# A change to a kernel

A Trainium2 kernel in raw Bass. Each change is traced through the code before it is run; then its result is given, and at the end why.

## The inputs

From the reference program:

~~~python
D_MODEL = 1024
BATCH = 1
SEQ = 256
DEPTH = 2
N_MIXERS = 3
N_HEADS = 8
HEAD_DIM = D_MODEL // N_HEADS
ROT_DIM = HEAD_DIM // 4
ROPE_THETA = 500000.0
MOBA_BLOCK = 256
MOBA_TOPK = 3
Q_CHUNK = 16
POOL_WINDOWS = (2, 4, 8, 16)
N_POOL_GROUPS = len(POOL_WINDOWS)
POOL_GROUP_DIM = D_MODEL // N_POOL_GROUPS
CONV_WIDTH = 3
D_FF = 4 * D_MODEL
NORM_EPS = 1e-6
NEG_INF = -1e30
DEPTH_2 = 1
N_MEM = 256
SSD_EXPAND = 2
D_INNER = SSD_EXPAND * D_MODEL
SSD_HEAD_DIM = 64
SSD_HEADS = D_INNER // SSD_HEAD_DIM
SSD_GROUPS = 4
SSD_STATE = 128
CONV_WIDTH_2 = 4
SSD_CHUNK = 128
XBC_DIM = D_INNER + 2 * SSD_GROUPS * SSD_STATE
MLA_HEADS = 16
QK_NOPE_DIM = 64
QK_ROPE_DIM = 32
QK_HEAD_DIM = QK_NOPE_DIM + QK_ROPE_DIM
V_HEAD_DIM = 64
Q_LORA_RANK = 384
KV_LORA_RANK = 256
ROPE_THETA_2 = 10000.0
Q_BLOCK = 128
XA_HEADS = 4
XA_HEAD_DIM = D_MODEL // XA_HEADS
N_EXPERT_GROUPS = 4
EXPERTS_PER_GROUP = 8
N_EXPERTS = N_EXPERT_GROUPS * EXPERTS_PER_GROUP
TOP_K = 2
D_EXPERT = 256
def setup_inputs(seed=0):
    out = dict(first_inputs(seed))
    for name, value in second_inputs(seed + 1).items():
        if name != "x":
            out[name + "_2"] = value
    return out
def setup_inputs(seed=0):
    import zlib
    import numpy as np
    out = dict(_drawn_inputs(seed))
    spreads = {}
    factors = {'conv_b_2': 2.972,
     'ssd_norm_2': 3.568,
     'q_a_norm_2': 5.51,
     'kv_a_norm_2': 8.0,
     'norm_xattn_2': 8.0,
     'norm_mem_2': 8.0,
     'norm_moe_2': 3.189,
     'b_router_group_2': 6.037,
     'b_router_expert_2': 7.08,
     'norm_final_2': 2.809}
    for name, (base, spread) in spreads.items():
        noise = np.random.default_rng([zlib.crc32(name.encode()), seed]).standard_normal(out[name].shape)
        drawn = base * np.exp(spread * noise) if base else spread * noise
        out[name] = jnp.asarray(drawn.astype(out[name].dtype))
    for name, factor in factors.items():
        out[name] = (out[name] * factor).astype(out[name].dtype)
    return out
~~~

## The kernel

This version passes the check below. Parts that the changes do not touch are left out, as marked.

~~~python
import math
from contextlib import ExitStack
import numpy as np
import concourse.bass as bass
from concourse import mybir
F32 = mybir.dt.float32
F32R = mybir.dt.float32r
BF16 = mybir.dt.bfloat16
I32 = mybir.dt.int32
ALU = mybir.AluOpType
ACT = mybir.ActivationFunctionType
AX_X = mybir.AxisListType.X
P = 128
TOK = 256
TB = TOK // P
D = 1024
KT = D // P
EPS = 1e-6
NEG = -1e30
H1 = 8
ROT = 32
DFF = 4096
FC = DFF // TOK
# ... lines 24 to 31 left out
MH, QK, NOPE, VH = 16, 96, 64, 64
# ... lines 33 to 37 left out
O_Z, O_XBC, O_DT = 0, DIN, DIN + XBC
# ... lines 39 to 41 left out
O_GS = O_KR + ROT
# ... lines 43 to 71 left out
A_MERGE, A_QH, A_KH, A_VH = 2048, 4096, 8192, 18432
A_XQ, A_XK, A_XV, A_MEM, A_MIN = 0, 2048, 4096, 8192, 10240
# ... lines 74 to 78 left out
M_UNITS, M_RAW, M_COLS, M_END = 0, 4096, 12288, 20480
# ... lines 80 to 121 left out
class Counts:
    def __init__(self):
        self.loads, self.fills, self.split, self.ordinal = {}, {}, [], {}
# ... lines 125 to 127 left out
    def load(self, key, freed_by=None, kind=None):
# ... lines 129 to 140 left out
    def done(self, key, halves=2):
        return 2 * self.ordinal[key] + halves
    def fill_each(self, stage, n, banks, units=None):
        for j in range(n):
            self.fill(banks[j % len(banks)], stage, j, units=units(j) if units else None)
# ... lines 146 to 155 left out
    def mlp(self, i):
        self.fill(2, "norm", 2 * i + 1)
        stage = f"mlp{i}"
# ... lines 159 to 165 left out
def plan():
# ... lines 167 to 197 left out
        for stage, first in (("z", 16), ("gates", 24)):
# ... lines 199 to 214 left out
    for j in range(4):
        c.fill(j % 2, "qh", j, units=c.done(("qb", j)))
        c.fill(4 + j % 2, "qr", j, units=c.done(("qb", j), 1))
    for j in range(2):
# ... lines 219 to 225 stand in the diff
    c.attention(LATENT)
    for j in range(4):
        c.load(("mout", j), kind="cols")
    c.fill_each("mout", 4, (0, 1, 6, 7), lambda j: c.done(("mout", j)))
    for j in range(4):
        c.load(("wo2", j), kind="cols")
    c.fill_each("wo2", 4, (4, 5), lambda j: c.done(("wo2", j)))
    c.fill_each("memT", 4, (0, 1, 2, 3))
    c.fill(0, "norm", 8)
    c.fill(0, "norm", 14)
    for stage, j in CROSSED_CHUNKS:
        c.load((stage, j), kind="k" if stage == "xkv" and j >= 4 else "cols")
# ... lines 238 to 256 left out
def build_two_blocks(nc, a, out):
    c = plan()
    W, FILL, SPLIT = c.loads, c.fills, c.split
    with ExitStack() as ctx:
# ... lines 261 to 284 left out
        rope_a = sb("rope_a", [P, 2, TOK])
# ... lines 286 to 299 left out
        with nc.sbuf_tensor("arena", [P, ARENA], F32) as arena:
# ... lines 301 to 303 left out
        with nc.sbuf_tensor("expert_cols", [P, M_END - M_COLS], F32R) as moe_cols:
# ... lines 305 to 311 left out
        xh = x_parts[:, 0:KT * TOK].rearrange("p (k t) -> p k t", k=KT)
        xl = x_parts[:, KT * TOK:].rearrange("p (k t) -> p k t", k=KT)
# ... lines 314 to 331 left out
        merged = at(A_MERGE, KT, TOK)
# ... lines 333 to 353 left out
        qh = at(A_QH, MH, TOK)
        kh = at(A_KH, MH, TOK)
        vh = at(A_VH, TB, D)
# ... lines 357 to 360 left out
        mem_in = at(A_MIN, TB, D)
        UNIT_ORDER = units_in_order()
# ... lines 363 to 392 left out
        before = cb_sb[:, 0:P]
        before_bits, ones_bits = (cb_sb[:, P + 64 * i:P + 64 * (i + 1)].bitcast(BF16) for i in range(2))
        mask_bits = kpe[:, 192:224].bitcast(BF16).rearrange("p (b e) -> p b e", b=TB)
        full = [sem(f"full{b}") for b in range(8)]
        made = [sem(f"made{b}") for b in range(8)]
        w_in = [sem(f"w_in{s}") for s in range(SLOTS)]
        s = {n: sem(n) for n in (
            "const_in", "rows_in", "x_in", "mem_in", "band_in", "pos_in", "par_in", "router_in", "zeros_set",
            "gain_in", "final_in", "back_in0", "back_in1", "unit_high", "unit_low", "unit_used", "scaled_x", "x_squared", "half_mean", "root_done",
            "rstd_ready", "masks_ready", "cleared", "nat_high", "nat_low", "sort_ready", "sorted_full", "sorted_high",
# ... lines 403 to 409 stand in the diff
            "folded", "fold_step", "acum_high", "acum_low", "row_ready",
            "conv_first", "col_ready", "y_scaled", "dve_both", "xt_ready", "xh_ready", "out_stored", "rt_sub",
            "rt_exp", "dt_u", "dt_e", "angle", "sines")}
        pair_in = [sem(f"pair_in{i}") for i in range(3)]
# ... lines 414 to 422 left out
        NORM = {
# ... lines 424 to 430 left out
            6: (qa, 3, "q_a_norm_2", 0, qa, None),
            7: (ckv, 2, "kv_a_norm_2", 0, ckv, None),
            14: (x, KT, "norm_xattn_2", 0, None, "wo2"),
        }
# ... lines 435 to 441 stand in the diff
        PIECES = {n: [(0, NORM[n][1])] if n in (6, 7) else [(k, k + 2) for k in range(0, NORM[n][1], 2)]
                  for n in NORM_ORDER if n != "merged"}
        SQ_NO, XN_NO, total, pieces = {}, {}, 0, 0
        for n in NORM_ORDER:
            XN_NO[n], SQ_NO[n] = total, pieces
            total += KT if n == "merged" else NORM[n][1]
            pieces += len(PIECES.get(n, ()))
        FOLDED = [1, 3, 8, 14]
        def norms_before(n):
            return [m for m in SPLIT_NORMS if m != "merged"].index(n)
# ... lines 452 to 474 left out
        def half_views(n, half):
            key, kind = SPLIT[n]
            slot = W[key][0]
            stage, j = key
# ... lines 479 to 493 left out
        def half_pieces(n, half):
            stage = SPLIT[n][0][0]
            _, src, high, low = half_views(n, half)
# ... lines 497 to 509 left out
        def _(sp):
            def rows_of(w, n):
                return w.rearrange("(k p) n -> p k n", p=P)[:, :, n]
            def wait_free(freed):
# ... lines 514 to 517 left out
                else:
                    b, _, n, _ = FILL[freed]
                    sp.wait_ge(full[b], n)
# ... lines 521 to 547 left out
            sp.dma_start(router_w[:, :, 0:EG], rows_of(a["w_router_group_2"][0], slice(0, EG))).then_inc(s["router_in"], 16)
            sp.dma_start(router_w[:, :, EG:], rows_of(a["w_router_expert_2"][0], slice(0, NE))).then_inc(s["router_in"], 16)
# ... lines 550 to 553 left out
            def mlp_loads(i):
                up = a["mlp_w_up"][i].rearrange("(k p) (c n) -> c p k n", p=P, n=TOK)
                down = a["mlp_w_down"][i].rearrange("(c k p) n -> c p k n", p=P, k=2)
                stage = f"mlp{i}"
                def up_down(it, n, parts=(0, 1), first=False):
                    for half in parts:
                        n0 = (2 * n - 1 + half) if n else 0
                        slot, _, freed = W[stage, n0]
                        if first:
                            wait_free(freed)
                        else:
                            sp.wait_ge(s["lo_ready"], it * 16 + 2 * (c.ordinal[stage, n0] - 3))
# ... lines 566 to 575 left out
                slot, _, freed = W[stage, 2 * FC - 1]
# ... lines 577 to 583 left out
            for j, (c0, n) in enumerate(((O_DT, SH + P), (O_QA + P, 2 * P), (O_KV, KLR), (O_KR, ROT))):
                load("win", j, rows_of(wi, slice(c0, c0 + n)), n)
            for j in WIN_ORDER[4:]:
                stage, first = ((O_XBC, 4), (O_Z, 16), (O_GS, 24))[j // 8 - 1 if j >= 16 else 0]
                at_column = stage + (j - first) * TOK
                load("win", j, rows_of(wi, slice(at_column, at_column + TOK)), TOK)
            for j in range(4):
                load("qb", j, rows_of(a["w_q_b_2"][0], slice(j * 4 * QK, (j + 1) * 4 * QK)), 4 * QK)
            for j in range(2):
                load("kvb", j, rows_of(a["w_kv_b_2"][0], slice(j * D, (j + 1) * D)), D)
            so = a["w_ssd_out_2"][0].rearrange("(c k p) n -> c p k n", p=P, k=2)
            for j in range(8):
                load("sout", j, so[j], D)
# ... lines 597 to 606 stand in the diff
            sp.dma_start(gain_pk[:], a["norm_moe_2"].rearrange("o (p k) -> p (o k)", p=P)).then_inc(s["gain_in"], 16)
            sp.dma_start(iota_row, a["consts"][:, C_N:]).then_inc(s["gain_in"], 16)
            wg, wu, wd = (a[name][0].rearrange("e (p k) n -> e p (k n)", p=P)
                          for name in ("w_exp_gate_2", "w_exp_up_2", "w_exp_down_2"))
            def which(n):
                if n < NE:
                    return slice(n, n + 1)
# ... lines 614 to 625 left out
            sp.wait_ge(s["units_done"], c.done(("xkv", 7)))
# ... lines 627 to 649 left out
        def _(pe):
            def open_bank(*key):
                b, n, _, _ = FILL[key]
                if n > 1:
                    pe.wait_ge(made[b], n - 1)
                return b
            def wait_made(*key):
                b, n, _, _ = FILL[key]
                pe.wait_ge(made[b], n)
            def weights(stage, j, k, n):
                slot, no, _ = W[stage, j]
                pe.wait_ge(w_in[slot], 16 * no)
                return ring[:, slot, 0:k * n].rearrange("p (k n) -> p k n", k=k)
            def norm_sum(n, squares=sq):
                tiles = NORM[n][1]
                b = open_bank("norm", n)
                for piece, (k0, k1) in enumerate(PIECES[n]):
                    pe.wait_ge(s["sq_ready"], SQ_NO[n] + piece + 1)
                    for k in range(k0, k1):
                        mm = pe.matmul(bank(b)[:, 0:TOK], ones, squares[:, k, :], start=(k == 0), stop=(k == tiles - 1))
                mm.then_inc(full[b], 1)
            def folded_sum(n, squares):
                b = open_bank("norm", n)
                pe.wait_ge(s["folded"], FOLDED.index(n) + 1)
                pe.matmul(bank(b)[:, 0:TOK], ones, squares[:, 0, :], start=True, stop=True).then_inc(full[b], 1)
            def column_of_row(*key):
# ... lines 676 to 680 left out
                mm.then_inc(full[b], 1)
# ... lines 682 to 688 left out
            def project(stage, j, key, src, parts=BOTH, n=TOK):
                b = open_bank(*key)
                w = weights(stage, j, KT, n)
                product(b, w, src, KT, parts).then_inc(full[b], 1)
# ... lines 693 to 696 left out
            def split_half(n, half, shift=0):
                _, _, high, low = half_views(n, half)
                pe.wait_ge(s["lo_ready"], shift + (2 * n + half + 1))
                return high, low
            def project_split(n, b, xn_from=None, shift=0, parts=(xh, xl), head_of=None):
                for m in range(2):
                    high, low = split_half(n, m, shift)
                    width = high.shape[2]
                    for k in range(KT):
                        if xn_from is not None and m == 0:
                            pe.wait_ge(s["xn_ready"], xn_from + k + 1)
                        if head_of is not None and m == 0:
                            wait_made("O", head_of(k))
                        mm = three(bank2(b)[0:width, m, :], high[:, k, :], low[:, k, :], parts[0][:, k, :],
                                   parts[1][:, k, :], k == 0, k == KT - 1)
                    mm.then_inc(s["units_done"], 1)
            def project_split_natural(n, b, parts=(xh, xl)):
                for half in range(2):
# ... lines 715 to 721 left out
                    mm.then_inc(s["units_done"], 1)
            def attention(at, scores, values, key_blocks, meanwhile=None):
                for i in range(at.heads + at.o_lag):
                    if i < at.heads:
                        b = open_bank("S", at.first + i)
                        scores(i, b).then_inc(full[b], 1)
                    n = i - at.t_lag
                    if 0 <= n < at.heads:
                        b = open_bank("T", at.first + n)
                        pe.wait_ge(s["p_ready"], P_NO[at] + (n + 1) * (1 if at.shared else 2))
# ... lines 732 to 735 left out
                        mm.then_inc(full[b], 1)
# ... lines 737 to 739 left out
                    if n >= 0:
# ... lines 741 to 744 left out
                        if n % at.pair == at.pair - 1:
                            mm.then_inc(full[b], 1)
            CAUSAL = ((0, 0), (P, P), (2 * P, 2 * P))
            CROSS = ((0, 0), (P, 2 * P), (2 * P, P), (3 * P, 3 * P))
            def mlp(i):
                stage = f"mlp{i}"
# ... lines 751 to 757 left out
                def down(it, n, last=False):
                    pe.wait_ge(s["hid_ready"], it * 4 + (FC * i + n + 1))
# ... lines 760 to 839 left out
            for half in range(2):
# ... lines 841 to 851 left out
                if half == 0:
# ... lines 853 to 858 left out
                    mm.then_inc(full[b], 1)
            pe.wait_ge(s["band_in"], 16)
            for g in range(4):
# ... lines 862 to 868 left out
                mm.then_inc(full[b], 1)
            mlp(1)
            banks = [open_bank("norm", n) for n in (4, 5)]
            for piece in range(KT // 2):
                for i, squares in enumerate((sq, sq_late)):
                    pe.wait_ge(s["sq_ready"], SQ_NO[5] + 2 * piece + i + 1)
                    for k in (2 * piece, 2 * piece + 1):
                        mm = pe.matmul(bank(banks[i])[:, 0:TOK], ones, squares[:, k, :], start=(k == 0), stop=(k == KT - 1))
                    if piece == KT // 2 - 1:
                        mm.then_inc(full[banks[i]], 1)
# ... lines 879 to 890 left out
            mm.then_inc(full[b], 1)
# ... lines 892 to 895 left out
            for g in range(NG):
                def decays(q):
# ... lines 898 to 902 left out
                    mm.then_inc(full[b], 1)
                def products():
# ... lines 905 to 912 left out
                    mm.then_inc(full[b], 1)
                    b = open_bank("bn", g)
                    pe.transpose(bank(b)[:, 0:P], xbc[:, ZT + g, 0:P], ident).then_inc(full[b], 1)
                def turn_inputs():
                    for ch in range(TB):
# ... lines 918 to 920 left out
                        mm.then_inc(full[b], 1)
                    decays(2)
                    decays(3)
                def state():
# ... lines 925 to 927 left out
                    pe.matmul(bank(b), bn_nat, xw, start=True, stop=True).then_inc(full[b], 1)
# ... lines 929 to 949 left out
                for half in range(2):
# ... lines 951 to 959 left out
                    mm.then_inc(full[b], 1)
            def ssd_out(i):
                if i < 16:
# ... lines 963 to 976 left out
                    mm.then_inc(s["units_done"], 1)
            pe.wait_ge(s["latent_low"], 1)
            for j in range(4):
                n = c.ordinal["qb", j]
                b, br = open_bank("qh", j), open_bank("qr", j)
                def no_rope(half):
                    _, high, low = half_pieces(n, half)[0]
# ... lines 984 to 993 left out
                mm.then_inc(s["units_done"], 1)
                no_rope(1).then_inc(s["units_done"], 1)
# ... lines 996 to 998 left out
            for part in range(4):
# ... lines 1000 to 1002 left out
                for tb in range(TB):
                    t = slice(tb * P, (tb + 1) * P)
                    key = ("vh", part // 2 * 2 + tb)
                    b = FILL[key][0] if part % 2 else open_bank(*key)
                    for k in range(2):
                        mm = three(bank2(b)[:, part % 2, :], xh[:, 3 + k, t], xl[:, 3 + k, t], high[:, k, 1], low[:, k, 1],
                                   k == 0, k == 1)
                    if part % 2:
                        mm.then_inc(full[b], 1)
                b = open_bank("kh", part)
                for m in range(2):
                    for k in range(2):
                        mc = slice(m * P, (m + 1) * P)
# ... lines 1016 to 1033 stand in the diff
                if j == 2:
                    pe.wait_ge(s["mem_in"], 16)
                    for i in range(4):
                        b = open_bank("memT", i)
                        for m in range(2):
                            for tb in range(TB):
                                mm = pe.transpose(bank2(b)[:, m, tb * P:(tb + 1) * P],
# ... lines 1041 to 1047 stand in the diff
            for j in range(4):
                project_split(c.ordinal["xkv", j], open_bank("xk", j), XN_NO[8] if j == 0 else None, parts=memory)
                if j == 1:
                    folded_sum(14, sq)
            def values_of(j):
                project_split_natural(c.ordinal["xkv", 4 + j], open_bank("xv", j), memory)
            def queries(j):
                project_split(c.ordinal["xq", j], open_bank("xq", j), XN_NO[14] if j == 0 else None)
# ... lines 1056 to 1078 left out
            def turn_x(j):
                wait_made("xo", j)
                for k in (2 * j, 2 * j + 1):
                    for tb in range(TB):
# ... lines 1083 to 1085 left out
                        if k % 4 == 3:
                            mm.then_inc(full[b], 1)
            def add_logits(j):
# ... lines 1089 to 1095 left out
                if j == KT // 2 - 1:
                    mm.then_inc(full[b], 1)
# ... lines 1098 to 1114 left out
            pe.matmul(bank(b)[:, 2 * NE:3 * NE], ones_bits, mask_bits[:, 1, :], start=False, stop=True,
                      skip_group_check=True).then_inc(full[b], 1)
# ... lines 1117 to 1142 left out
            def gate_up(n, units):
# ... lines 1144 to 1148 left out
                for u in units:
                    i, _, high, low = unit_views(n, u)
# ... lines 1151 to 1166 left out
            def down(n):
# ... lines 1168 to 1170 left out
                for k in range(2):
                    i, _, high, low = unit_views(n, 4 + k)
# ... lines 1173 to 1190 left out
        def _(act):
            def wait_full(*key):
                b, _, n, by_units = FILL[key]
                act.wait_ge(s["units_done"] if by_units else full[b], n)
                return b
            def wait_made(*key):
                b, n, _, _ = FILL[key]
                act.wait_ge(made[b], n)
            fed = [0]
            def high_half(n, half, it=0, body=0):
                slot, no, _ = W[SPLIT[n][0]]
# ... lines 1202 to 1204 left out
                if u >= UNITS:
                    act.wait_ge(s["units_done"], it * (2 * body) + (u - UNITS + 1))
                for src, high, _ in half_pieces(n, half):
                    ins = act.activation(high, src, ACT.Copy)
                ins.then_inc(s["hi_ready"], 1)
            def feed(halves=1):
                for _ in range(min(halves, 2 * len(SPLIT) - fed[0])):
                    high_half(fed[0] // 2, fed[0] % 2)
                    fed[0] += 1
# ... lines 1214 to 1224 stand in the diff
                        act.wait_ge(s["xt_ready"], KT * norms_before(n) + k + 1)
                    act.activation(PARTS.get(n, (xh, xl))[0][:, k, :], place[:, k, :], ACT.Copy,
                                   scale=0.5 if n == "merged" else 1.0).then_inc(s["xh_ready"], 1)
            def column_scaled(dst, *key):
# ... lines 1229 to 1232 left out
            def squares_late(n, halves):
                feed(halves)
                norm_parts(n)
                for j in range(KT // 2):
                    act.activation(sq_late[:, 2 * j:2 * j + 2, :], x[:, 2 * j:2 * j + 2, :],
                                   ACT.Square).then_inc(s["sq_ready"], 1)
            def squares(n, only=None):
                src, _, _, _, _, after = NORM[n]
                for j, (k0, k1) in enumerate(PIECES[n]):
# ... lines 1242 to 1253 left out
                    act.activation(sq[:, first + k0:first + k1, :], src[:, k0:k1, :],
                                   ACT.Square).then_inc(s["sq_ready"], 1)
            def root(n):
                b = wait_full("norm", n)
                if XN_NO[n]:
                    act.wait_ge(s["xn_ready"], XN_NO[n])
# ... lines 1260 to 1270 left out
            def attention(at, segments, high, meanwhile=None):
                prob, probT = PROB[at], PROB_T[at]
                for i in range(at.heads + at.o_lag):
                    if i < at.heads:
                        n = at.first + i
                        act.wait_ge(s["att_max"], 2 * (n + 1))
                        for e, (c0, c1) in enumerate(segments):
                            act.activation(prob[:, i % at.bufs, c0:c1], prob[:, i % at.bufs, c0:c1], ACT.Exp,
                                           bias=smax[:, n % 3, e:e + 1],
                                           accum_out=ssum[:, n % 3, e:e + 1]).then_inc(s["exp_done"], 1)
                    n = i - at.t_lag
                    if 0 <= n < at.heads:
                        if n >= at.t_bufs:
                            wait_full("O", at.lead(n - at.t_bufs))
# ... lines 1285 to 1294 left out
                    if n >= 0 and n % at.pair == at.pair - 1:
                        b = wait_full("O", at.lead(n))
# ... lines 1297 to 1307 left out
            def rope1_back(p):
                act.wait_ge(s["roped"], p + 1)
                for q in range(2):
                    j = 2 * p + q
                    act.activation(qk[0:ROT, 2 * j:2 * j + 2, :], rope_raw[q * ROT:(q + 1) * ROT, p % 2],
                                   ACT.Copy).then_inc(s["rope_done"], 1)
            for j in range(8):
# ... lines 1315 to 1318 left out
                if j >= 4 and j % 2 == 0:
                    act.wait_ge(s["rope_done"], j - 2)
# ... lines 1321 to 1339 left out
            def mlp_hidden(i):
                u, first = FILL[f"mlp{i}", "first"]
                def step(it, n, last=False):
# ... lines 1343 to 1346 left out
                    act.wait_ge(s["units_done"], it * 16 + 2 * (first + (2 * n - 1 if n else 0)) + 2)
# ... lines 1348 to 1378 left out
            for j in range(KT // 2):
                wait_made("mlp1y", j)
                act.activation(sq[:, 2 * j:2 * j + 2, :], x[:, 2 * j:2 * j + 2, :], ACT.Square).then_inc(s["sq_ready"], 1)
                for k in (2 * j, 2 * j + 1):
                    ins = act.activation(sq_late[:, k, :], x[:, k, :], ACT.Square, scale=col("norm_final", k))
                ins.then_inc(s["sq_ready"], 1)
# ... lines 1385 to 1390 left out
            act.wait_ge(s["xn_ready"], XN_NO[5])
# ... lines 1392 to 1417 left out
            for j in range(12):
# ... lines 1419 to 1426 left out
                if j == 5:
                    act.wait_ge(s["xn_ready"], XN_NO[6])
# ... lines 1429 to 1450 left out
            for g in range(NG):
# ... lines 1452 to 1487 left out
                if g == NG - 1:
                    act.activation(xh[:, 0:3, :], qa, ACT.Copy).then_inc(s["latent_high"], 1)
                    act.activation(xh[:, 3:5, :], ckv, ACT.Copy).then_inc(s["latent_high"], 1)
# ... lines 1491 to 1494 left out
            for j in range(4):
                if j == 0:
                    act.wait_ge(s["y_ready"], 2 * NG)
                b = wait_full("qh", j)
                act.activation(heads_of(qh, j)[:, :, 0, :], bank2(b)[0:NOPE], ACT.Copy)
                act.activation(heads_of(qh, j)[:, :, 1, :], bank2(b)[NOPE:P], ACT.Copy).then_inc(made[b], 1)
# ... lines 1501 to 1510 left out
            def z_high(j):
                if j >= 2:
                    act.wait_ge(s["units_done"], c.done(("sout", j - 2)))
                act.wait_ge(s["xn_ready"], XN_NO[10] + 2 * j + 2)
                act.activation(hid_h[:, j % 2, :].rearrange("p (k t) -> p k t", k=2), zs[:, 2 * j:2 * j + 2, :],
                               ACT.Copy).then_inc(s["z_high"], 1)
            for part in range(4):
                if part % 2 == 0:
                    b = wait_full("kh", part)
                    act.activation(heads_of(kh, part)[:, :, 0, :], bank2(b)[0:NOPE], ACT.Copy)
                    act.activation(heads_of(kh, part)[:, :, 1, :], bank2(b)[NOPE:P], ACT.Copy).then_inc(made[b], 1)
                else:
                    for tb in range(TB):
                        copy_out(vh[:, tb, part // 2 * 512:(part // 2 + 1) * 512], "vh", part // 2 * 2 + tb, view=bank)
# ... lines 1525 to 1529 left out
                    z_high(i // 2 + 1)
                feed(1)
            attention(LATENT, CAUSAL, one_tile, between2)
# ... lines 1533 to 1540 stand in the diff
            norm_parts(8)
            feed(4)
            squares(14)
            for j in range(4):
# ... lines 1545 to 1548 left out
                if j == 2:
                    norm_parts(14)
# ... lines 1551 to 1565 left out
            def unit_high(i):
                n, u = UNIT_ORDER[i]
                _, src, high, _ = unit_views(n, u)
# ... lines 1569 to 1670 left out
        def _(dve):
            steps = [0]
            def link(ins):
                steps[0] += 1
                ins.then_inc(s["dve_step"], 1)
                dve.wait_ge(s["dve_step"], steps[0])
            def wait_full(*key):
                b, _, n, by_units = FILL[key]
                dve.wait_ge(s["units_done"] if by_units else full[b], n)
                return b
            def wait_made(*key):
                b, n, _, _ = FILL[key]
                dve.wait_ge(made[b], n)
# ... lines 1684 to 1689 left out
            def feed(halves=1):
                for _ in range(min(halves, 2 * len(SPLIT) - fed[0])):
                    low_half(fed[0] // 2, fed[0] % 2)
                    fed[0] += 1
# ... lines 1694 to 1700 stand in the diff
                dve.tensor_tensor(low[:, k, :], PLACE.get(n, sq)[:, k, :], high[:, k, :].bitcast(F32),
                                  ALU.subtract).then_inc(s["xn_ready"], 1)
            def low_parts(n):
                for k in range(KT):
                    low_part(n, k)
            def scaled_norm(n):
                src, tiles, gain, first, _, _ = NORM[n]
# ... lines 1708 to 1712 left out
            def norm_parts(n, gain, inverse):
                for k in range(KT + 1):
                    if k < KT:
                        dve.scalar_tensor_tensor(sq[:, k, :], x[:, k, :], gain(k), inverse,
                                                 ALU.mult, ALU.mult).then_inc(s["xt_ready"], 1)
                    if k:
                        low_part(n, k - 1)
            def norm(n, halves=0, tail=0):
                src, tiles, gain, first, dst, _ = NORM[n]
# ... lines 1722 to 1724 left out
                if n not in SPLIT_NORMS:
                    for k in range(tiles):
                        dve.scalar_tensor_tensor(dst[:, k, :], src[:, k, :], col(gain, first + k), std[:, 1, :],
                                                 ALU.mult, ALU.mult).then_inc(s["xn_ready"], 1)
# ... lines 1729 to 1736 left out
            def add_to_x(stage, j):
                b = wait_full(stage, j)
# ... lines 1739 to 1746 left out
            def rope1(p):
# ... lines 1748 to 1750 left out
                r, t = slice(0, 2 * ROT), rope_raw[:, p % 2]
                link(turn_pairs(t, rope_a[r], rope_b[r], pair_bcast(sin_t[r, :]), pair_bcast(cos_t[r, :])))
                dve.tensor_tensor(t, rope_a[r], rope_b[r], ALU.add).then_inc(s["roped"], 1)
            def rope_key():
                wait_made("small", 3)
                r = slice(64, 64 + ROT)
                link(turn_pairs(kpe[r, :], rope_a[r, 0, :], rope_b[r, 0, :], sin_t[r, :], cos_t[r, :]))
                dve.tensor_tensor(kpe[r, :], rope_a[r, 0, :], rope_b[r, 0, :], ALU.add).then_inc(s["kpe_roped"], 1)
            def rope2(j):
                b = wait_full("qr", j)
# ... lines 1761 to 1774 stand in the diff
                prob = PROB[at]
                norm_lag = at.t_lag - 1
                for i in range(at.heads + at.low_lag):
                    if i < at.heads:
                        n, buf = at.first + i, i % at.bufs
                        b = wait_full("S", n)
# ... lines 1781 to 1788 left out
                        wait_made("S", n)
                        for e, (c0, c1) in enumerate(segments):
                            dve.tensor_reduce(smax[:, n % 3, e:e + 1], prob[:, buf, c0:c1], AX_X, ALU.max,
                                              negate=True).then_inc(s["att_max"], 1)
# ... lines 1793 to 1795 left out
                    if 0 <= j < at.heads:
                        n, buf = at.first + j, j % at.bufs
                        dve.wait_ge(s["exp_done"], 2 * (n + 1))
# ... lines 1799 to 1803 left out
                        for e, (c0, c1) in enumerate(segments[0:1] if at.shared else segments):
                            dve.tensor_scalar(prob[:, buf, c0:c1], prob[:, buf, c0:c1], srec[:, n % 3, e:e + 1],
                                              None, ALU.mult).then_inc(s["p_ready"], 1)
# ... lines 1807 to 1809 left out
                    if n >= 0 and n % at.pair == at.pair - 1:
                        b = wait_full("O", at.lead(n))
# ... lines 1812 to 1880 left out
            def mlp_square(i):
                u, first = FILL[f"mlp{i}", "first"]
                def step(it, n, last=False):
# ... lines 1884 to 1892 left out
                    dve.tensor_tensor(hid_l[:, b, :], sgate[:, b, :], hid_h[:, b, :].bitcast(F32),
                                      ALU.subtract).then_inc(s["hid_ready"], 1)
# ... lines 1895 to 1957 left out
            for k in range(KT):
                dve.scalar_tensor_tensor(x[:, k, :], x[:, k, :], col("norm_final", k), std[:, 1, :],
                                         ALU.mult, ALU.mult).then_inc(s["xn_ready"], 1)
# ... lines 1961 to 2035 left out
            def gated_y(g):
                for half in range(2):
# ... lines 2038 to 2048 left out
                    dve.tensor_tensor(zt, rope_a[:], zt, ALU.mult).then_inc(s["y_ready"], 1)
# ... lines 2050 to 2057 left out
            def z_scaled(j):
                dve.wait_ge(s["y_ready"], j + 1)
                for k in (2 * j, 2 * j + 1):
                    dve.scalar_tensor_tensor(zs[:, k, :], zs[:, k, :], col("ssd_norm_2", k), inverse_of(j // 2),
                                             ALU.mult, ALU.mult).then_inc(s["xn_ready"], 1)
# ... lines 2063 to 2067 left out
            def latent_norm(n):
                src, tiles, gain, first, dst, _ = NORM[n]
# ... lines 2070 to 2072 left out
                for k in range(tiles):
                    dve.scalar_tensor_tensor(dst[:, k, :], src[:, k, :], col(gain, first + k), inverse,
                                             ALU.mult, ALU.mult).then_inc(s["xn_ready"], 1)
            wait_made("dtT", 0)
            for g in range(NG):
# ... lines 2078 to 2114 left out
                if g == NG - 1:
                    for i, (k0, k1, src) in enumerate(((0, 3, qa), (3, 5, ckv))):
                        dve.wait_ge(s["latent_high"], i + 1)
                        dve.tensor_tensor(xl[:, k0:k1, :], src, xh[:, k0:k1, :].bitcast(F32),
                                          ALU.subtract).then_inc(s["latent_low"], 1)
# ... lines 2120 to 2127 stand in the diff
                dve.tensor_copy(four[:, :, 0, :], bank2(b)[0:NOPE])
                dve.tensor_copy(four[:, :, 1, :], bank2(b)[NOPE:P]).then_inc(made[b], 1)
# ... lines 2130 to 2139 stand in the diff
                if i in (0, 4, 8):
                    ssd_rstd(i // 4 + 1)
                if i % 2 == 0 and i < 14:
                    z_low(i // 2 + 1)
                if i % 2 and i < 12:
                    z_scaled((i + 3) // 2)
            attention(LATENT, CAUSAL, float(QK) ** -0.5, True, one_tile, between2, early2)
            feed(1)
            for j in range(4):
                b = wait_full("souty", j)
                dve.scalar_tensor_tensor(merged[:, 2 * j:2 * j + 2, :], gates[:, 2 * j:2 * j + 2, :], 1.0, bank2(b),
                                         ALU.add, ALU.mult).then_inc(made[b], 1)
            for j in range(4):
                feed(2 if j < 3 else 0)
                b = wait_full("mout", j)
# ... lines 2155 to 2158 left out
                wait_made("mout", j)
# ... lines 2160 to 2178 left out
            def unit_low(i):
                _, src, high, low = unit_views(*UNIT_ORDER[i])
# ... lines 2181 to 2387 left out
        def _(pool):
            def wait_full(*key):
                b, _, n, _ = FILL[key]
                pool.wait_ge(full[b], n)
            def wait_made(*key):
                b, n, _, _ = FILL[key]
                pool.wait_ge(made[b], n)
            folds = [0]
            def fold(n, squares):
                pool.wait_ge(s["sq_ready"], SQ_NO[n] + KT // 2)
# ... lines 2398 to 2404 left out
                ins.then_inc(s["folded"], 1)
            fold(1, sq_late)
            fold(3, sq_late)
            pool.wait_ge(s["y_ready"], 2 * NG)
# ... lines 2409 to 2418 stand in the diff
                pool.wait_ge(s["places_ready"], 1)
                for tb in range(TB):
                    for choice in range(2):
                        i = 4 * late + choice * TB + tb
# ... lines 2423 to 2463 left out
~~~

## The check

Each version is built for the chip and then run in the instruction-level simulator with its race detector on. The run must end, and the outputs must be finite and agree with the reference within bounds. A version can fail by a data race, a semaphore race, a deadlock, NaN or inf, wrong values, a read of memory that it has not written, or a refusal by the build. The simulator fills memory that was never written with NaN and refuses most reads of bytes that still belong to an earlier tile.

## Change 1, to the kernel above

~~~diff
--- before.py
+++ after.py
@@ -219,7 +219,7 @@
         c.load(("kvb", j), kind="cols")
     for j in range(4):
         c.fill(j % 2, "kh", j, units=c.done(("kvb", j // 2), 1 + j % 2))
-    c.fill_each("vh", 4, (4, 5))
+    c.fill_each("vh", 4, (2, 3))
     for j in range(8):
         c.load(("sout", j), kind="cols")
     c.fill_each("souty", 4, (4, 5, 6, 7), lambda j: c.done(("sout", 7), 1 + j // 2))
@@ -403,7 +403,7 @@
             "sorted_low", "windows_ready", "window_high", "window_low", "ids_ready", "places_ready", "more_ready",
             "silu_done", "act_done", "act_full", "act_high", "act_low", "y_copied", "final_sums", "final_root",
             "final_ready", "before_ready", "nat_copied",
-            "sq_ready", "xn_ready", "dve_step", "att_max", "exp_done", "p_ready", "rope_done", "hid_ready",
+            "sq_ready", "xn_ready", "dve_step", "att_max", "exp_done", "p_ready", "rope_done", "queries_roped", "queries_moved", "hid_ready",
             "gate_silu", "z_high", "z_low", "srec_ready", "p_second", "dt_ready", "conv_done", "xw_ready", "cs_ready", "ea_ready", "dec_ready",
             "m_ready", "y_ready", "z_tanh", "ssd_roots", "kpe_copied", "kpe_roped", "rope_raw", "roped", "tables_moved", "hi_ready",
             "lo_ready", "units_done", "hid_high", "o_high", "both_ready", "latent_high", "latent_low",
@@ -435,7 +435,8 @@
         SPLIT_NORMS = [0, 1, 2, 3, 5, "merged", 8, 14]
         PLACE = {"merged": merged, 8: mem}
         PARTS = {8: (mem_high, mem_low)}
-        READ_UNTIL = {"merged": ("mout", 3), 14: ("wo2", 3)}
+        PARTS["merged"] = tuple(moe_cols[:, (2 + i) * KT * TOK:(3 + i) * KT * TOK].rearrange("p (k t) -> p k t", k=KT)
+                                for i in range(2))
         for g in range(NG):
             NORM[10 + g] = (zs[:, 4 * g:4 * g + 4, :], 4, "ssd_norm_2", 4 * g, zs[:, 4 * g:4 * g + 4, :], None)
         NORM_ORDER = [0, 1, 2, 3, 5, 4, 6, 7, 10, 11, 12, 13, "merged", 8, 14]
@@ -597,10 +598,6 @@
             late_weights = {"mout": "w_mla_out_2", "wo2": "w_o_2", "xkv": "w_xkv_2", "xq": "w_xq_2", "xo": "w_xo_2"}
             for stage, j in ([("mout", j) for j in range(4)] + [("wo2", j) for j in range(4)] + CROSSED_CHUNKS
                              + [("xo", j) for j in range(4)]):
-                if (stage, j) == ("xkv", 0):
-                    b, _, n_o, _ = FILL["O", H1 + MH - 2]
-                    sp.wait_ge(full[b], n_o)
-                    sp.dma_start(mem_in, a["mem_2"].rearrange("a (b p) d -> p (a b) d", p=P)).then_inc(s["mem_in"], 16)
                 load(stage, j, rows_of(a[late_weights[stage]][0], slice(j * TOK, (j + 1) * TOK)), TOK)
             b, _, n_o, _ = FILL["O", H1 + MH + XH - 1]
             sp.wait_ge(full[b], n_o)
@@ -1016,18 +1013,21 @@
                         mm = three(bank2(b)[:, m, :], high[:, k, 0, mc], low[:, k, 0, mc], xh[:, 3 + k, :], xl[:, 3 + k, :], k == 0, k == 1)
                 mm.then_inc(s["units_done"], 1)
             def scores2(h, b):
+                if h % 4 == 0:
+                    wait_made("kh", h // 4)
                 pe.matmul(bank(b)[:, 0:P], qh[0:QK, h, 0:P], kh[0:QK, h, 0:P], start=True, stop=True)
                 return pe.matmul(bank(b)[:, P:3 * P], qh[0:QK, h, P:TOK], kh[0:QK, h, :], start=True, stop=True)
             def values2(h, b, pt):
+                if h % 8 == 0:
+                    for tb in range(TB):
+                        wait_made("vh", h // 8 * 2 + tb)
                 o = bank(b)[64 * (h % 2):64 * (h % 2) + 64, :]
                 pe.matmul(o[:, 0:TOK], vh[:, 0, h * VH:(h + 1) * VH], pt[:, 0:TOK], start=True, stop=False,
                           skip_group_check=True)
                 return pe.matmul(o[:, P:TOK], vh[:, 1, h * VH:(h + 1) * VH], pt[:, TOK:TOK + P],
                                  start=False, stop=True, skip_group_check=True)
-            pe.wait_ge(s["rope_done"], 8 + MH)
+            pe.wait_ge(s["queries_moved"], 16 * MH)
             pe.wait_ge(s["kpe_copied"], 16)
-            for key in (("kh", 2), ("kh", 3), ("vh", 2), ("vh", 3)):
-                wait_made(*key)
             attention(LATENT, scores2, values2, CAUSAL, ssd_out)
             for j in range(4):
                 project_split(c.ordinal["mout", j], open_bank("mout", j), head_of=None if j else lambda k: H1 + 2 * k)
@@ -1041,7 +1041,8 @@
                                                   mem_in[:, tb, (2 * i + m) * P:(2 * i + m + 1) * P], ident)
                         mm.then_inc(full[b], 1)
             for j in range(4):
-                project_split(c.ordinal["wo2", j], open_bank("wo2", j), XN_NO["merged"] if j == 0 else None)
+                project_split(c.ordinal["wo2", j], open_bank("wo2", j), XN_NO["merged"] if j == 0 else None,
+                              parts=PARTS["merged"])
                 if j == 0:
                     folded_sum(8, sq)
             memory = mem_high, mem_low
@@ -1214,11 +1215,9 @@
             def copy_out(dst, *key, view=None):
                 b = wait_full(*key)
                 act.activation(dst, view(b) if view else bank2(b), ACT.Copy).then_inc(made[b], 1)
-            def norm_parts(n):
-                if n in READ_UNTIL:
-                    act.wait_ge(s["units_done"], c.done(READ_UNTIL[n]))
+            def norm_parts(n, k0=0, k1=KT):
                 place = PLACE.get(n, sq)
-                for k in range(KT):
+                for k in range(k0, k1):
                     if n == "merged":
                         act.wait_ge(s["y_ready"], 2 * NG + k // 2 + 1)
                     else:
@@ -1533,8 +1532,9 @@
             feed(6)
             for j in range(4):
                 copy_out(mem[:, 2 * j:2 * j + 2, :], "memT", j)
+            norm_parts("merged", 0, 6)
             squares(8)
-            norm_parts("merged")
+            norm_parts("merged", 6, KT)
             feed(4)
             root(8)
             feed(2)
@@ -1694,7 +1694,8 @@
             def low_part(n, k):
                 dve.wait_ge(s["xh_ready"], KT * SPLIT_NORMS.index(n) + k + 1)
                 if n == "merged":
-                    dve.scalar_tensor_tensor(xl[:, k, :], merged[:, k, :], 0.5, xh[:, k, :].bitcast(F32),
+                    high, low = PARTS[n]
+                    dve.scalar_tensor_tensor(low[:, k, :], merged[:, k, :], 0.5, high[:, k, :].bitcast(F32),
                                              ALU.mult, ALU.subtract).then_inc(s["xn_ready"], 1)
                     return
                 high, low = PARTS.get(n, (xh, xl))
@@ -1761,14 +1762,12 @@
                 if j == 0:
                     dve.wait_ge(s["y_ready"], 2 * NG)
                     dve.wait_ge(s["tables_moved"], 2)
-                else:
-                    dve.wait_ge(s["rope_done"], 8 + 4 * j)
+                if j >= 2:
+                    dve.wait_ge(s["queries_moved"], 64 * (j - 1))
                 a, t = rope_a[:, j % 2, :], rope_b[:, j % 2, :]
                 turn_pairs(bank(b)[:, 0:TOK], a, t, sin_t[:], cos_t[:]).then_inc(made[b], 1)
                 wait_made("qr", j)
-                for q in range(4):
-                    r = slice(q * ROT, (q + 1) * ROT)
-                    dve.tensor_tensor(qh[NOPE:QK, 4 * j + q, :], a[r], t[r], ALU.add).then_inc(s["rope_done"], 1)
+                dve.tensor_tensor(a, a, t, ALU.add).then_inc(s["queries_roped"], 1)
             outputs = [0]
             def attention(at, segments, scale, masked, low, meanwhile=None, early=None):
                 w = segments[-1][1]
@@ -2120,8 +2119,8 @@
                 feed(2)
             gated_y(NG - 1)
             for j in range(4):
+                rope2(j)
                 feed(2)
-                rope2(j)
             def keys_out(part):
                 b = wait_full("kh", part)
                 four = kh[0:NOPE, 4 * part:4 * part + 4, :].rearrange("p (m e) t -> p m e t", e=2)
@@ -2130,10 +2129,10 @@
             keys_out(1)
             ssd_rstd(0)
             z_scaled(0)
-            z_scaled(1)
             feed(2)
             z_low(0)
             keys_out(3)
+            z_scaled(1)
             def early2(i):
                 feed(1)
             def between2(i):
@@ -2409,10 +2408,17 @@
             pool.wait_ge(s["kpe_roped"], 1)
             kb = kpe[64:64 + ROT, :].rearrange("p (o t) -> p o t", o=1).to_broadcast([ROT, MH, TOK])
             pool.dma_start(kh[64:64 + ROT, :, :], kb).then_inc(s["kpe_copied"], 16)
+            for j in range(4):
+                pool.wait_ge(s["queries_roped"], j + 1)
+                for q in range(4):
+                    pool.dma_start(qh[NOPE:QK, 4 * j + q, :], rope_a[q * ROT:(q + 1) * ROT, j % 2, :]).then_inc(
+                        s["queries_moved"], 16)
             pool.wait_ge(s["zeros_set"], 1)
             blank = zeros[:].bitcast(F32).rearrange("p (j n) -> p j n", j=1).to_broadcast([P, D // TOK, TOK])
             for rows in range(0, 2 * TOK, P):
                 pool.dma_start(ytab[rows:rows + P, :].rearrange("p (j n) -> p j n", n=TOK), blank).then_inc(s["cleared"], 16)
+            wait_full("S", H1 + MH - 1)
+            pool.dma_start(mem_in, a["mem_2"].rearrange("a (b p) d -> p (a b) d", p=P)).then_inc(s["mem_in"], 16)
             fold(8, sq)
             fold(14, sq)
             def gather(late):
~~~

### Trace

1. Hunks in order.
 - plan: `vh` fills move from banks 4, 5 to banks 2, 3.
 - semaphores: `queries_roped` and `queries_moved` are new.
 - `PARTS["merged"]` gets two 2048-column views of `moe_cols`; `READ_UNTIL` goes.
 - sp: the `mem_in` load and its wait on the last latent `O` leave.
 - PE: `wait_made` for `kh` and `vh` moves into `scores2`/`values2`; the wait for roped queries becomes `queries_moved` >= 16*16 = 256; `wo2` reads `PARTS["merged"]`.
 - ACT: `norm_parts` takes a range and loses a wait; the merged parts split into 0..5 before `squares(8)` and 6, 7 after.
 - DVE: `low_part` writes the new low; `rope2` adds in place in `rope_a` and waits on `queries_moved`; `rope2(j)` now precedes `feed(2)`; `z_scaled(1)` moves after `keys_out(3)`.
 - Pool: 16 DMAs from `rope_a` to `qh`; the `mem_in` load after the last latent `S`.

2. Banks 2, 3 for `vh`. PE takes `open_bank(*key)` for parts 0 and 2, and ACT's `copy_out(vh..., "vh", ...)` runs for parts 1 and 3, before ACT's `attention(LATENT, ...)`. Each `bank2(b)` is 2*256 fp32 = 2 KiB, one bank. Any later fill of 2 or 3 waits on `made` through `open_bank`, and ACT's copies do not need the attention. Closed by those two lines; the banks of `LATENT` itself are left out.

3. The waits moved on PE. `scores2` waits at h = 0, 4, 8, 12 for `kh` parts 0..3; each part is four heads (`4 * part:4 * part + 4`). `values2` waits at h = 0 for `vh` 0, 1 and at h = 8 for 2, 3; 512 columns are eight heads of 64. Every part is waited for before its first read. ACT makes kh 0, 2 and DVE makes kh 1, 3 before their own attention loops, so no cycle forms.

4. New home of the merged parts. `M_COLS` = 12288 and the views start at 4096 and 6144, so the arena columns would be 16384..18432 and 18432..20480, ending at `M_END`. The low view coincides with `vh` (18432 + 2*1024 = 20480). Can DVE overwrite `vh` while `values2` reads it? The merged tail waits for `mout`, whose first product carries `wait_made("O", head_of(k))` for all eight k, that is pairs up to H1+14. All values are therefore finished on PE first. What lay in 16384..18432 before is not printed. PE waits on `xn_ready` from `XN_NO["merged"]`, and each low follows its high through `xh_ready`, so both views are written before `wo2` reads them.

5. `READ_UNTIL` removed. For merged it protected `xh`, no longer written by that norm. For 14 it kept `xh` until `wo2` had read it; `wo2` now reads `moe_cols`. `mout` still reads `xh`, but norm 14's parts wait on `xt_ready`, which follows the sum after `wo2`, later on PE than `mout`. Nothing is exposed there.

6. ACT's split. `norm_parts("merged", 0, 6)` waits up to `y_ready` 2*NG + 3, so mout 0..2 on DVE. PE issues mout 0..3 and the memT transposes before `wo2`, and the ACT `feed(6)` precedes. `squares(8)` comes later but nothing in mout 0..2 needs it on the printed lines. The xh_ready count still rises k = 0..7.

7. `mem_in`. Columns 10240..12288 are kh heads 8..15. `wait_full("S", H1 + MH - 1)` is head 23, the last latent score; matmuls complete in program order, so every kh read is past. Pool's earlier `kpe_copied` write into kh is covered by PE's wait for 16. The PE still waits on `mem_in` 16. Closed.

8. `rope2(j)` before `feed(2)`: can DVE wait for a query whose low half it has not yet fed? Let F be the qb halves fed before the loop. The old code runs `keys_out(1)` after F + 8 halves, and that needs kvb 0 half 1, the tenth half counting eight qb halves. So F >= 2. `rope2(j)` needs 2j + 2 halves and has F + 2j. No deadlock. `z_scaled(1)` keeps its order among the xn_ready increments, and ACT's `z_high(1)` comes in its attention stage.

9. Pool DMAs, legality. Source `rope_a[q*32:(q+1)*32, j % 2, :]` is [32, 256], destination `qh[64:96, 4j+q, :]` the same; DMA may cross partitions. ACT writes qh rows 0..63 only. Pool has already waited for `y_ready` 2*NG, the same bound rope2 used for that region. PE's 256 is the total of 16 DMAs * 16, so that final wait is exact.

10. Reuse of `rope_a`. Trip j = 0 writes half 0, trip 1 half 1, neither waiting on moves. Trip 2 rewrites half 0 after `dve.wait_ge(s["queries_moved"], 64 * (j - 1))`, that is 64; trip 3 waits for 128. Does 64 mean that the four DMAs of j = 0 are finished?

11. Pool's loop waits only `pool.wait_ge(s["queries_roped"], j + 1)`. DVE posts 2 at the end of trip 1, before it reaches the wait of trip 2. So Pool may have issued the four DMAs of j = 1 while those of j = 0 are in flight. All eight add to the single semaphore `queries_moved`, 128 possible increments against a threshold of 64.

12. Does issue order on the Pool queue save it? The Trainium skill's page on DMA says each DMA is counted by engines that finish independently, that nothing orders DMAs across the 16 engines, and that with two DMAs in flight on one semaphore a wait can pass on the later one's early increments; it asks for one semaphore per in-flight slot. No printed line makes Pool wait on j = 0's completion before issuing j = 1. So 64 can be met by a mix, and DVE's `turn_pairs` could then overwrite half 0 under a DMA still reading it. Trip 3 has the same shape: 128 with the DMAs of j = 2 possibly issued.

13. Other shared DMA semaphores printed: `router_in` has two printed DMAs, with waits not shown; `w_in` and `pair_in` are kept per slot, and `mem_in` has one DMA. The intermediate thresholds on `queries_moved` are the only new partial waits over several DMAs.

14. Ranking. Steps 2 to 9 give no certain fault on the printed lines. Step 12 is a wait that different increments can satisfy, with a possible overwrite of `rope_a` behind it; the ambiguous wait itself is met first. The forecast is a semaphore race on `queries_moved` at `rope2(2)`, with a pass left open if the simulator treats one queue's DMAs as finishing in order.

Verdict before the run: it fails with a semaphore race (chance of passing: 21 in 100).

### Result

The version failed with a semaphore race.

~~~text
SemaphoreRace: DVE (I-14170) waits for semaphore $174 queries_moved >= 64, which can be met by Pool (I-16136) (incremented it to 16), Pool (I-16137) (incremented it to 32), Pool (I-16138) (incremented it to 48), Pool (I-16139) (incremented it to 64) and also by Pool (I-16137) (incremented it to 32), Pool (I-16138) (incremented it to 48), Pool (I-16139) (incremented it to 64), Pool (I-16141) (incremented it to 80): on hardware the wait may pass after either.
~~~

## Trying a fix

Steps 11 and 12 found this: I-16136 to I-16139 are the j = 0 moves, I-16141 the first of j = 1, and either mix reaches `queries_moved` >= 64. Pool must hold each group until the earlier groups have landed; that also orders trip 3's 128.

~~~diff
--- before.py
+++ after.py
@@ -2411,4 +2411,6 @@
             for j in range(4):
                 pool.wait_ge(s["queries_roped"], j + 1)
+                if j:
+                    pool.wait_ge(s["queries_moved"], 64 * j)
                 for q in range(4):
                     pool.dma_start(qh[NOPE:QK, 4 * j + q, :], rope_a[q * ROT:(q + 1) * ROT, j % 2, :]).then_inc(
~~~

Pool now waits for 64, 128 and 192 before groups 1, 2 and 3, so every increment that DVE's 64 and 128 do not count follows those they do. PE's 256 remains the total. No cycle arises: the moves already issued need nothing further from Pool. The remaining risk is a hidden second fault, such as a later use of `rope_a` or the earlier contents of columns 16384 to 18432, neither fully printed. Chance of passing: 80 in 100.

The patched version passed the check.

The pass confirms that the ambiguous wait is gone (not run on a chip). The patch cures the fault but adds more order than one semaphore for each half of `rope_a` would need: Pool no longer overlaps one group's DMAs with the next. The wait for 192 is surplus, since group 3 follows `queries_roped` 4, posted after trip 3's wait. The other hunks were not tested alone. The forecast on `rope_a` and the arena rests on left-out lines.

## Why change 1 failed

The Trainium skill's DMA page gives the rule: DMAs in flight on one semaphore can fill each other's count. For such DMAs, an uncounted increment is safe only if ordered after the wait or after the counted ones. Before, DVE wrote `qh` itself, and `rope_done` rose with its own instructions, so on the printed lines no DMA read `rope_a`.

On a chip, by that page, `turn_pairs` could overwrite half 0 under a j = 0 DMA, giving wrong query rows (not run).

The trace in hindsight. The forecast was right. Steps 10 to 12 decided it, and they hold.

Step 13's list of shared DMA semaphores is incomplete: `gain_in` takes two printed DMAs and `cleared` four, though neither is a new partial wait. Step 4's arena aliasing of `moe_cols` and step 6's `y_ready` producer rest on left-out lines.

The result settles step 14's doubt: for this wait, on one semaphore that they share, the checker does not take one queue's DMAs as finishing in order. The pass of the patched version, which keeps the other hunks, fits steps 2 to 9 in the simulator.

To carry over. When a copy loop over alternating buffers moves onto DMAs, count how many can be in flight on one semaphore at each partial wait. If an increment that the wait does not count is ordered neither after the wait nor after the counted increments, the wait does not show that the older buffer's DMAs have finished.
